# A change to a kernel

A Trainium2 kernel in raw Bass. Each change is traced through the code before it is run; then its result is given, and at the end why.

## The inputs

From the reference program:

~~~python
D_MODEL = 1024
BATCH = 1
SEQ = 512
DEPTH = 1
MEM_LEN = 256
EPS = 1e-6
POOL_WINDOWS = (2, 4, 8, 16)
POOL_GROUPS = len(POOL_WINDOWS)
POOL_GROUP_DIM = D_MODEL // 8
POOL_WIDTH = POOL_GROUPS * POOL_GROUP_DIM
MAX_WINDOW = max(POOL_WINDOWS)
SWA_HEAD_DIM = 64
SWA_HEADS = D_MODEL // SWA_HEAD_DIM
SWA_KV_HEADS = 2
SWA_GROUP = SWA_HEADS // SWA_KV_HEADS
SWA_WIDTH = SWA_HEADS * SWA_HEAD_DIM
SWA_KV_WIDTH = SWA_KV_HEADS * SWA_HEAD_DIM
WINDOW = 128
BLOCK = 128
ROPE_THETA = 10000.0
MEM_HEADS = 4
MEM_HEAD_DIM = D_MODEL // 8
MEM_WIDTH = MEM_HEADS * MEM_HEAD_DIM
N_BRANCHES = 3
IN_WIDTH = POOL_WIDTH + SWA_WIDTH + 2 * SWA_KV_WIDTH + MEM_WIDTH + N_BRANCHES * D_MODEL
PEER_HEADS = 8
N_KEYS = 128
N_EXPERTS = N_KEYS * N_KEYS
PEER_KEY_DIM = 256
PEER_HALF = PEER_KEY_DIM // 2
PEER_TOPK = 16
PEER_CHUNK = 128
NEG_INF = -1e30
kernel_name = "hybrid_pool_swa_mem_peer_block"
_drawn_inputs = setup_inputs
def setup_inputs(seed: int = 0) -> dict:
    key = jax.random.key(seed)
    ks = jax.random.split(key, 24)
    L, D = DEPTH, D_MODEL
    nrm = jax.random.normal
    x = nrm(ks[0], (BATCH, SEQ, D), jnp.float32)
    mem = nrm(ks[1], (BATCH, MEM_LEN, D), jnp.float32)
    positions = (jnp.arange(SEQ, dtype=jnp.int32)[None, :]
                 + jax.random.randint(ks[2], (BATCH, 1), 0, 1024, dtype=jnp.int32))
    return {
        "x": x,
        "mem": mem,
        "positions": positions,
        "norm1_g": 1.0 + 0.05 * nrm(ks[3], (L, D), jnp.float32),
        "mem_norm_g": 1.0 + 0.05 * nrm(ks[4], (L, D), jnp.float32),
        "w_in": nrm(ks[5], (L, D, IN_WIDTH), jnp.float32) * D ** -0.5,
        "w_pool": nrm(ks[6], (L, POOL_GROUPS, POOL_GROUP_DIM, POOL_GROUP_DIM), jnp.float32) * POOL_GROUP_DIM ** -0.5,
        "pool_scale": 1.0 + 0.1 * nrm(ks[7], (L, POOL_WIDTH), jnp.float32),
        "attn_sinks": 0.5 * nrm(ks[8], (L, SWA_HEADS), jnp.float32),
        "w_mem_kv": nrm(ks[9], (L, D, 2 * MEM_WIDTH), jnp.float32) * D ** -0.5,
        "w_branch_pool": nrm(ks[10], (L, POOL_WIDTH, D), jnp.float32) * POOL_WIDTH ** -0.5,
        "w_branch_swa": nrm(ks[11], (L, SWA_WIDTH, D), jnp.float32) * SWA_WIDTH ** -0.5,
        "w_branch_mem": nrm(ks[12], (L, MEM_WIDTH, D), jnp.float32) * MEM_WIDTH ** -0.5,
        "w_out": nrm(ks[13], (L, D, D), jnp.float32) * D ** -0.5,
        "norm2_g": 1.0 + 0.05 * nrm(ks[14], (L, D), jnp.float32),
        "peer_w_q": nrm(ks[15], (L, D, PEER_HEADS * PEER_KEY_DIM), jnp.float32) * D ** -0.5,
        "peer_sub_keys": nrm(ks[16], (L, PEER_HEADS, 2, N_KEYS, PEER_HALF), jnp.float32) * PEER_HALF ** -0.5,
        "peer_u": nrm(ks[17], (L, N_EXPERTS, D), jnp.float32) * D ** -0.5,
        "peer_v": nrm(ks[18], (L, N_EXPERTS, D), jnp.float32) * 0.5,
        "final_norm_g": 1.0 + 0.05 * nrm(ks[19], (D,), jnp.float32),
    }
def setup_inputs(seed=0):
    import zlib
    import numpy as np
    out = dict(_drawn_inputs(seed))
    spreads = {}
    factors = {'mem_norm_g': 3.722, 'attn_sinks': 8.0}
    for name, (base, spread) in spreads.items():
        noise = np.random.default_rng([zlib.crc32(name.encode()), seed]).standard_normal(out[name].shape)
        drawn = base * np.exp(spread * noise) if base else spread * noise
        out[name] = __import__('jax').numpy.asarray(drawn.astype(out[name].dtype))
    for name, factor in factors.items():
        out[name] = (out[name] * factor).astype(out[name].dtype)
    return out
~~~

## The kernel

This version passes the check below. Parts that the changes do not touch are left out, as marked.

~~~python
import math
from contextlib import ExitStack
import concourse.bass as bass
import numpy as np
from concourse import mybir
T, D, P = 512, 1024, 128
TT, KC = T // P, D // P
M = 256
MT = M // P
TD = T - P
DENSE = slice(P, T)
HEAD, WINDOW = 64, 128
POOL_WINDOWS = (2, 4, 8, 16)
PAD = max(POOL_WINDOWS)
PEER_H, TOPK, NKEYS = 8, 16, 128
HK = PEER_H * TOPK
NEXP = NKEYS * NKEYS
NI = NEXP // P
# ... lines 19 to 26 left out
S_U = S_PQ + 2 * PEER_H
S_EV = S_U + NI
CHUNKS = S_EV + NI
RAW = 4
Q_ORDER = [q // 2 + 4 * (q % 2) for q in range(8)]
R_KM, R_K, R_V, R_POOL, R_Q, R_QM, R_PQ, R_U = 0, 4, 5, 6, 10, 18, 22, 38
I_PLAIN, I_GATES = 60, 48
I_SPREAD = 2
I_TAIL = NI - I_PLAIN - I_GATES
TOK_I = TD // I_GATES
STAGE_T = 48
BLOCKS = TD // STAGE_T
PER = STAGE_T // TOK_I
GROUP = 8
SMALLS = 6
QUARTERED = 28
AHEAD = 6
SLOTS = 8
# ... lines 45 to 62 stand in the diff
    f32, f32r, f16, u32, i32 = (mybir.dt.float32, mybir.dt.float32r, mybir.dt.float16,
                                mybir.dt.uint32, mybir.dt.int32)
    ACT, ALU, AX = mybir.ActivationFunctionType, mybir.AluOpType, mybir.AxisListType
    with ExitStack() as ctx:
        arena_size = 212800
        arena = ctx.enter_context(nc.sbuf_tensor("arena", [P, arena_size], mybir.dt.uint8))
        arena_at = int(nc.sbuf_base) - arena_size
        assert arena_at % 32 == 0
        class Place:
            def __init__(self, at):
                self.at = at
            def __call__(self, name, shape, dt=f32):
                size = int(np.prod(shape)) * (2 if dt == f16 else 4)
                line = 512 if size % 512 == 0 else 64
                at = (arena_at + self.at + line - 1) // line * line
                t = nc.alloc_sbuf_tensor_at(name, [P] + list(shape), dt, offset=at)
                self.at = at - arena_at + size
                assert self.at <= arena_size, (name, self.at)
# ... lines 81 to 88 left out
        subkeys = keep("subkeys", [2 * PEER_H, NKEYS])
        abuf = Place(keep.at - 4 * 2 * PEER_H * NKEYS)("abuf", [4, TD])
# ... lines 91 to 95 left out
        iota_b = keep("iota_b", [NKEYS], f16)
        grid16 = keep("grid16", [TOPK, TOPK], f16)
# ... lines 98 to 109 left out
        front = keep.at
# ... lines 111 to 119 left out
        assert s.at <= y.at
        a = Place(y.at)
# ... lines 122 to 128 left out
        pos_i = Place(a.at)("pos_i", [T], i32)
        vT = Place(a.at + 4 * T)("vT", [T])
        qr = a("qr", [2, T])
        swp = a("swp", [T])
        k_rot = Place(a.at)("k_rot", [T])
        prob0 = a("prob0", [TT, 2, 2 * WINDOW])
        probT = a("probT", [2, T])
        g = Place(y.at)
# ... lines 137 to 140 left out
        p = Place(max(a.at, g.at))
# ... lines 142 to 146 left out
        prob1 = Place(max(a.at, g.at))("prob1", [TT, 2, 2 * WINDOW])
        assert TT * 2 * 2 * WINDOW * 4 <= p.at - max(a.at, g.at)
        prob = (prob0, prob1)
        r = Place(front)
        assert 4 * 4 * TD <= 4 * 2 * PEER_H * NKEYS
        IF = r("IF", [TT, HK])
        JF = r("JF", [TT, HK])
        FV = r("FV", [TT, HK])
        asel = r("asel", [HK])
        wsel = r("wsel", [HK])
        idx = r("idx", [2, HK], u32)
        x2n = Place(r.at)("x2n", [TT, D])
        gain2 = Place(r.at + 4 * TT * D)("gain2", [D])
        rows = r("rows", [SLOTS, D])
        late = r.at
        assert late <= y.at
        sc = r("sc", [2 * PEER_H, NKEYS])
        chosen = Place(r.at)("chosen", [2, PEER_H, TOPK, TOPK], f16)
        cand = r("cand", [PEER_H, TOPK * TOPK])
        cand2 = r("cand2", [PEER_H, TOPK * TOPK])
        top = r("top", [TT, 2 * PEER_H, TOPK])
        topi = r("topi", [TT, 2 * PEER_H, TOPK], u32)
        rest = r("rest", [EARLY, NKEYS])
        top2 = r("top2", [2, PEER_H * TOPK, 2], f16)
        fin = r("fin", [PEER_H, TOPK])
        fpos = r("fpos", [HK], u32)
        fsel = r("fsel", [2, HK], u32)
        fsel2 = r("fsel2", [2, HK], f16)
        first_id = r("first_id", [HK])
        scur2 = cand2
        qs = r("qs", [2, T])
# ... lines 178 to 188 stand in the diff
        a_in = v("a_in", [8, TD])
        g_in = v("g_in", [2, BLOCKS, GROUP, STAGE_T])
        wf = v("wf", [2, TD])
        wT_hi = v("wT_hi", [2, TD], f32r)
        wT_lo = v("wT_lo", [2, TD], f32r)
        gfin = v("gfin", [D])
        junk = v("junk", [D])
        both01 = ctx.enter_context(nc.psum_tensor("both01", [P, 1024], f32))
        bank = [both01[:, 0:512], both01[:, 512:1024]]
        bank += [ctx.enter_context(nc.psum_tensor(f"bank{b}", [P, 512], f32)) for b in range(2, 8)]
        def mem_scores(u, n):
            return bank[2 + 2 * (u % 2) + n // 2][:, n % 2 * M:(n % 2 + 1) * M]
        def sem(name):
            return ctx.enter_context(nc.semaphore(name))
        raw_loaded = [sem(f"raw_loaded{i}") for i in range(RAW)]
        hi_ready, lo_ready, chunk_used = sem("hi_ready"), sem("lo_ready"), sem("chunk_used")
        value_lo_ready = sem("value_lo_ready")
        proj_read = sem("proj_read")
# ... lines 207 to 232 left out
        a_stored = [sem("a_stored0"), sem("a_stored1")]
# ... lines 234 to 238 left out
        gathered = [sem(f"gathered{i}") for i in range(SLOTS)]
# ... lines 240 to 253 left out
        def _(sp):
            stream = dram["stream"]
            a_rows = dram["a"]
            g_rows = dram["g"]
            def load(n, slot, fresh=False, value=None):
                if value is not None:
                    sp.wait_ge(value_lo_ready, value)
                elif not fresh:
                    sp.wait_ge(lo_ready, n - RAW + 1)
                sp.dma_start(raw[:, slot, :], stream[bass.ds(n, 1), :, :].rearrange("n p c -> p (n c)")
                             ).then_inc(raw_loaded[slot], 16)
            sp.dma_start(mem_sb[:, 0, :], dram["mem"][0:P, :]).then_inc(mem_loaded, 16)
            for n in range(2):
                load(n, n, fresh=True)
            for t in range(TT):
                sp.dma_start(x_sb[:, t, :], dram["x"][t * P:(t + 1) * P, :]).then_inc(x_loaded[t], 16)
            for n in range(2, RAW):
                load(n, n, fresh=True)
            smalls = [(pscale[:, :], dram["pscale"]),
                      (wpool[:, :, :], dram["wpool"]), (sinks[:, :], dram["sinks"].broadcast_to([P, 16])),
                      (freq[:, :], dram["freq"]), (pos_i[:, :], dram["positions"].broadcast_to([P, T])),
                      (subkeys[:, :, :], dram["subkeys"])]
            assert len(smalls) == SMALLS
            for dst, src in smalls:
                sp.dma_start(dst, src).then_inc(small_loaded, 16)
            first_u = S_U + AHEAD
            assert first_u % RAW == 0
            with sp.Fori(RAW, S_OUT // RAW * RAW + RAW + 1, RAW) as n0:
                for k in range(RAW):
                    load(n0 + k, k)
            sp.wait_ge(chunk_used, S_OUT)
            sp.dma_start(gain2[:, :], dram["gain2"].broadcast_to([P, D])).then_inc(gain2_loaded, 16)
# ... lines 286 to 296 stand in the diff
                sp.dma_start(g_rows[piece * q:(piece + 1) * q, :, bass.ds(block, 1), :].rearrange(
                                 "g j b c -> j g (b c)"),
                             gstage[:, half, rows, :].rearrange("j (g i) t -> j g (i t)", i=GROUP)
                             ).then_inc(g_stored[half], 16)
# ... lines 301 to 314 stand in the diff
                        if k < 4:
                            store_g(b0 + (half - 1), 1 - half, k)
            gate_block(0, 0, first=True)
            gate_block(0, 1)
            with sp.Fori(2, BLOCKS - 1, 2) as b0:
                for half in range(2):
                    gate_block(b0, half)
            def reload_a(j0, dj, fresh=False):
                slot = dj % 4
                if not fresh:
                    sp.wait_ge(weighted, j0 * 2 + (2 * dj - 6))
                sp.dma_start(a_in[:, 2 * slot:2 * slot + 2, :].rearrange("p n c -> p (n c)"),
                             a_rows[bass.ds(j0 + dj, 1), :, :].rearrange("n p c -> p (n c)")
                             ).then_inc(a_loaded[slot], 16)
            def reload_g(group, slot, done=None):
                if done is not None:
                    sp.wait_ge(weighted, done)
                sp.dma_start(g_in[:, slot, :, :, :].rearrange("j b i t -> j (b i t)"),
                             g_rows[bass.ds(group, 1), :, :, :].rearrange("g j b c -> j (g b c)")
                             ).then_inc(g_loaded[slot], 16)
            for k in range(I_TAIL):
# ... lines 336 to 343 stand in the diff
                    store_g(BLOCKS - 1, 1, k)
                if k == I_TAIL - 3:
                    for half in range(2):
                        sp.wait_ge(g_stored[half], 16 * 4 * BLOCKS // 2)
                    reload_g(0, 0)
                    for j in range(4):
                        if j < 2:
                            sp.wait_ge(a_stored[j], 32)
                        reload_a(0, j, fresh=True)
            for parity in range(2):
                sp.wait_ge(a_stored[parity], 16 * NI // 4)
            sp.dma_start(gfin[:, :], dram["gfin"].broadcast_to([P, D])).then_inc(gfin_loaded, 16)
            nxt = first_u + NI
            left = CHUNKS - nxt
            def value_step(j0, k, more=True, again=True):
                if more:
                    load(j0 * 2 + (nxt + k), (nxt + k) % RAW, value=j0 * 2 + (nxt + k - RAW + 1 - S_EV))
                if k % 2 and again:
                    reload_a(j0, k // 2 + 4)
# ... lines 363 to 368 left out
            with sp.Fori(1, NI // 16 - 1) as b0:
                for k in range(16):
                    if k % 8 == 0:
                        reload_g(b0 * 2 + (k // 8 + 1), (k // 8 + 1) % 2, done=b0 * 16 + k)
                    value_step(b0 * 8, k)
            for k in range(16):
                i = NI - 16 + k
                if k == 0:
                    reload_g(NI // GROUP - 1, 1, done=i)
                value_step((NI - 16) // 2, k, more=i < left, again=i // 2 + 4 < NI // 2)
            for t in range(TT):
                sp.wait_ge(final_ready, t + 1)
                sp.dma_start(out[t * P:(t + 1) * P, :], x_sb[:, t, :]).then_inc(out_stored, 16)
            sp.wait_ge(out_stored, 16 * TT)
        @block.gpsimd
        def _(pool):
# ... lines 385 to 396 left out
            pool.iota(iota_b[:, :], pattern=[[1, NKEYS]], base=0, channel_multiplier=0,
# ... lines 398 to 402 left out
            def low(n, k, pieces=1):
                pool.wait_ge(hi_ready, n + 1)
                for at in range(0, D, D // pieces):
                    cols = slice(at, at + D // pieces)
# ... lines 407 to 409 left out
            with pool.Fori(0, QUARTERED - RAW + 1, RAW) as n0:
                for k in range(RAW):
                    low(n0 + k, k, pieces=4)
            with pool.Fori(QUARTERED, S_U // RAW * RAW - RAW + 1, RAW) as n0:
# ... lines 414 to 417 left out
            table = dram["stream"].rearrange("n p c -> (n p) c")
            def gather(g):
                if g == 0:
                    pool.wait_ge(ids_ready, 1)
                if g >= SLOTS:
                    pool.wait_ge(dotted, g - SLOTS + 1)
                pool.indirect_dma_start(rows[:, g % SLOTS, :], None, table,
                                        bass.IndirectOffsetOnAxis(idx[:, g // HK, g % HK:g % HK + 1], 0)
                                        ).then_inc(gathered[g % SLOTS], 16)
            g = 0
            for c in range(2 * NI):
                if c < NI:
                    low(S_U + c, S_U + c)
                while g < 2 * HK and gather_after(g) <= c:
# ... lines 432 to 434 left out
        def _(pe):
# ... lines 436 to 462 left out
            def project(n, rn, rhs, cols=T, strict=False, before=None):
                chunk(n)
                if strict:
                    pe.wait_ge(proj_read, rn)
                elif rn >= 2:
                    pe.wait_ge(proj_read, rn - 1)
# ... lines 469 to 506 left out
            def turn_values():
                pe.wait_ge(proj_read, R_V + 1)
# ... lines 509 to 589 left out
            for u in range(4):
                pe.wait_ge(proj_read, R_QM + u + 1)
# ... lines 592 to 604 left out
            with pe.Fori(0, KC - 2 + 1, 2) as c0:
# ... lines 606 to 650 left out
            def queries(c0, dc, before=None):
                rn = R_PQ + dc
                chunk(c0 + (S_PQ + dc))
                pe.wait_ge(proj_read, c0 + (rn - 1))
                product(bank[rn % 2][:, :], (S_PQ + dc) % 2, hT, before=before)
            def sub_scores(c0, dc):
                b = dc % 2
                pe.wait_ge(proj_read, c0 + (R_PQ + dc + 1))
                pe.wait_ge(sub_read, c0 + (dc + 1))
                for t in range(TT):
                    last = pe.matmul(bank[2 + b][:, t * P:(t + 1) * P], qs[:, b, t * P:(t + 1) * P],
                                     subkeys[:, bass.ds(c0 + dc, 1), :], start=True, stop=True)
                last.then_inc(sub_done, 1)
            queries(0, 0, before=next_turn)
            with pe.Fori(0, 2 * PEER_H - 3, 2) as c0:
# ... lines 666 to 671 left out
            def experts(i0, di):
                n, rn = S_U + di, R_U + di
                pe.wait_ge(proj_read, rn - 1 + i0)
                dense_product(bank[6 + rn % 2][:, 0:TD], n + i0, n % 2)
            with pe.Fori(0, I_PLAIN - I_SPREAD - 2 + 1, 2) as i0:
                for di in range(2):
                    experts(i0, di)
            pe.wait_ge(sub_read, 2 * PEER_H + 2)
            pe.wait_ge(retrieved, 1)
            for j, src in enumerate((IF, JF, FV)):
                for t in range(1, TT):
                    last = pe.transpose(bank[2 + j][:, (t - 1) * P:t * P], src[:, t, :], ident[:, :])
                last.then_inc(spread, 1)
            for di in range(I_SPREAD):
                experts(I_PLAIN - I_SPREAD, di)
            pe.wait_ge(spread_read, 1)
            with pe.Fori(0, I_GATES - 2 + 1, 2) as i0:
                for di in range(2):
                    experts(i0 + I_PLAIN, di)
                    for b in range(2):
                        pe.wait_ge(gate_read, i0 * 2 + (2 * di + b + 1))
                        if b == 0:
                            pe.wait_ge(hot_ready, i0 + (di + 1))
# ... lines 695 to 701 stand in the diff
                for di in range(2):
                    experts(i0, di)
            pe.wait_ge(gate_read, 2 * I_GATES + 2)
            def weigh(i0, di, first=False, final=False):
                n, slot = S_EV + di, di % 2
                assert S_EV % 2 == 0
                def both(t, lhs, w, start=False, stop=False):
                    for half in range(2):
                        last = pe.matmul(bank[2 * t + half][:, :], lhs[:, slot, (t - 1) * P:t * P],
                                         w[:, slot, half * 512:(half + 1) * 512], start=start, stop=stop)
                    return last
                pe.wait_ge(hi_ready, n + i0 + 1)
                pe.wait_ge(weighted_hi, i0 + (di + 1))
                for t in range(1, TT):
                    if first and t == TT - 1:
                        pe.wait_ge(proj_read, R_U + NI)
                    both(t, wT_hi, w_hi, start=first)
                pe.wait_ge(weighted_lo, i0 + (di + 1))
                if not final:
                    for t in range(1, TT):
                        both(t, wT_lo, w_hi)
                    pe.wait_ge(value_lo_ready, i0 + (di + 1))
                    for t in range(1, TT):
                        last = both(t, wT_hi, w_lo)
                else:
                    pe.wait_ge(value_lo_ready, i0 + (di + 1))
                    for t in range(1, TT):
                        both(t, wT_lo, w_hi)
                        last = both(t, wT_hi, w_lo, stop=True)
# ... lines 731 to 735 left out
            with pe.Fori(2, NI - 2 - 2 + 1, 2) as i0:
                for di in range(2):
                    weigh(i0, di)
            for i in range(NI - 2, NI):
                weigh(0, i, final=(i == NI - 1))
        @block.scalar
        def _(act):
            step = Steps(act, act_step)
            act.dma_start(mem_sb[:, 1, :], dram["mem"][P:2 * P, :]).then_inc(mem_loaded, 16)
            act.dma_start(gains[:, :, :], dram["gains"]).then_inc(gains_loaded, 16)
# ... lines 746 to 777 left out
            for h in range(4):
# ... lines 779 to 783 left out
                act.activation(kmT[:, h, :], bank[(R_KM + h) % 2][:, 0:M], ACT.Copy).then_inc(proj_read, 1)
# ... lines 785 to 809 left out
            act.wait_ge(proj_read, R_K + 1)
            act.activation(vT[:, :], bank[R_V % 2][:, :], ACT.Copy).then_inc(proj_read, 1)
# ... lines 812 to 839 left out
            def next_q(n, ahead=True):
# ... lines 841 to 844 left out
                else:
                    act.wait_ge(chunk_used, S_Q + n + 2)
                    act.activation(qr[:, (n + 1) % 2, :], bank[0][:, :], ACT.Copy).then_inc(proj_read, 1)
# ... lines 848 to 890 left out
            with act.Fori(0, KC - 4 + 1, 4) as c0:
                for dc in range(4):
# ... lines 893 to 896 left out
                            act.wait_ge(branch_read, c0 * 3 + (3 * dc + 3))
                        if q < 3:
                            act.wait_ge(chunk_used, c0 * GATE_CHUNKS + (base + 1))
                            act.activation(sg[:, q, :], bank[q][:, :], ACT.Sigmoid).then_inc(gated, 1)
                    act.wait_ge(merged, c0 + (dc + 1))
                    act.activation(mg_hi[:, bass.ds(c0 + dc, 1), :], part[:, 0:1, :], ACT.Copy).then_inc(merged_hi, 1)
            for k in range(KC - 1):
                split(S_OUT + k + 2)
            for t in range(TT):
                act.wait_ge(x2_ready, t + 1)
                deviation(x2n, x_sb, t, t)
            split(S_OUT + KC - 1 + 2)
            for k in range(KC):
                turn_high(2, 2 * KC, k)
            with act.Fori(0, 2 * PEER_H - 4 + 1, 4) as c0:
                for dc in range(4):
                    base = S_PQ + dc
# ... lines 914 to 920 stand in the diff
                if not (isinstance(i0, int) and i0 + di < 4):
                    if di % 2 == 0:
# ... lines 923 to 937 stand in the diff
                    if not first:
# ... lines 939 to 945 stand in the diff
                            act.activation(gstage[:, half, :, t0:t0 + TOK_I // 2].rearrange("p i t -> p t i"),
                                           bank[2 + b][:, :].rearrange("p (t i) -> p t i", i=NKEYS),
                                           ACT.Copy, scale=1.0 / GATE_SCALE).then_inc(gate_read, 1)
            gates_out(0, first=True)
            with act.Fori(1, BLOCKS // 2) as b0:
                gates_out(b0)
# ... lines 952 to 964 stand in the diff
                    split(S_EV + di + 2, loop=i0)
            with act.Fori(0, GELU_I - 4 + 1, 4) as i0:
                weigh_four(i0)
            act.wait_ge(dotted, HK)
            act.activation(asel[:, :], asel[:, :], ACT.Gelu_apprx_tanh).then_inc(selected, 1)
            with act.Fori(GELU_I, NI - 4 - 4 + 1, 4) as i0:
                weigh_four(i0)
            for i in range(NI - 4, NI - 1):
                weigh_high(0, i + 1)
                if i < NI - 2:
                    split(S_EV + i + 2)
            for t in range(TT):
                act.wait_ge(x3_ready, t + 1)
                step(act.activation(junk[:, :], x_sb[:, t, :], ACT.Square, accum_out=ssum[:, t:t + 1]))
                act.activation(std[:, t:t + 1], ssum[:, t:t + 1], ACT.Sqrt, scale=1.0 / D,
                               bias=eps[:, :]).then_inc(final_std, 1)
        @block.vector
        def _(dve):
# ... lines 983 to 1036 left out
            def rotate_bank(j, rn, dst):
                dve.wait_ge(swapped, j + 1)
                dve.tensor_tensor(dst, bank[rn % 2 if j < 3 else 0][:, :], cosT[:, :], ALU.mult).then_inc(proj_read, 1)
# ... lines 1040 to 1045 left out
            def window(gi):
                dve.wait_ge(chunk_used, S_POOL + gi + 1)
                if gi == 0:
                    dve.wait_ge(proj_read, R_V + 1)
                if gi >= 1:
                    dve.wait_ge(pooled, gi)
                dve.tensor_copy(sA[:, PAD:], bank[(R_POOL + gi) % 2][:, :]).then_inc(proj_read, 1)
                dve.wait_ge(proj_read, R_POOL + gi + 1)
# ... lines 1054 to 1082 left out
            for u in range(8):
# ... lines 1084 to 1087 left out
                for b in range(4):
                    j, h = b // 2, b % 2
                    dve.wait_ge(scored, 4 * u + b + 1)
                    seen = mask[:, :, :] if j == 0 else mask[:, 1:2, :].broadcast_to([P, 2, 2 * WINDOW])
# ... lines 1092 to 1103 left out
                snk = sinks[:, 2 * u:2 * u + 2].unsqueeze(1).broadcast_to([P, TT, 2])
# ... lines 1105 to 1108 left out
                if u < 7:
                    dve.wait_ge(proj_read, R_Q + u + 2)
# ... lines 1111 to 1141 left out
            with dve.Fori(0, KC) as c:
# ... lines 1143 to 1151 left out
                dve.tensor_tensor(mg_lo[:, bass.ds(c, 1), :], part[:, 0:1, :],
                                  mg_hi[:, bass.ds(c, 1), :].bitcast(f32), ALU.subtract).then_inc(merged_lo, 1)
# ... lines 1154 to 1191 left out
                key_tops(c)
            dve.wait_ge(proj_read, R_U)
            dve.wait_ge(gain2_loaded, 16)
            dve.tensor_tensor(both01[:, :], x2n[:, 0, :], gain2[:, :], ALU.mult)
            key_tops(2 * PEER_H - 1)
            dve.wait_ge(sub_read, 2 * PEER_H + 2)
            hrow = lambda buf, h: buf[:, h, :]
            s1 = lambda buf, c: buf[:, c // 2, c % 2 * NKEYS:(c % 2 + 1) * NKEYS]
            all2 = "p h (a b) -> p h a b"
            def expert_dot(k0, dk):
                slot = dk % SLOTS
                dve.wait_ge(gathered[slot], k0 * (16 // SLOTS) + (dk // SLOTS + 1) * 16)
                dve.scalar_tensor_tensor(out=rows[:, slot, :], in0=rows[:, slot, :], scalar=1.0, in1=both01[:, :],
                                         op0=ALU.mult, op1=ALU.mult, accum_out=asel[:, bass.ds(k0 + dk, 1)]
                                         ).then_inc(dotted, 1)
            work, dots = -DOT_LEAD, None
            def spend(us):
                nonlocal work, dots
                if dots is not None:
                    work += us
                    if work >= dots * DOT_EVERY and dots < GATE_DOTS0:
                        expert_dot(0, dots)
                        dots += 1
            def best(src, spare, vals, inds, us):
                for s_, v_ in zip(src, vals):
                    dve.max(v_[:, 0:8], s_)
                    spend(us)
                dve.drain()
                for s_, z_, v_, i_ in zip(src, spare, vals, inds):
                    dve.max_index(i_[:, 0:8], v_[:, 0:8], s_)
                    dve.match_replace(z_, v_[:, 0:8], s_, BELOW)
                    spend(2 * us)
                dve.drain()
                for z_, v_ in zip(spare, vals):
                    dve.max(v_[:, 8:16], z_)
                    spend(us)
                dve.drain()
                for z_, v_, i_ in zip(spare, vals, inds):
                    dve.max_index(i_[:, 8:16], v_[:, 8:16], z_)
                    spend(us)
                dve.drain()
            grid = [P, PEER_H, TOPK, TOPK]
            pick4 = cand[:, :, :].rearrange(all2, a=TOPK)
            both_q = [P, 2 * PEER_H, TOPK, TOPK]
            by_two = [P, 2 * PEER_H * TOPK, TOPK // 2, 2]
            picked = chosen[:, :, :, :, :].rearrange("p q h a k -> p (q h) a k")
            def retrieve(t):
                if t >= EARLY:
                    best([sc[:, c, :] for c in range(2 * PEER_H)], [s1(cand2, c) for c in range(2 * PEER_H)],
                         [top[:, t, c, :] for c in range(2 * PEER_H)],
                         [topi[:, t, c, :] for c in range(2 * PEER_H)], 0.3)
                tops = top[:, t, :, :].rearrange("p (h q) k -> p h q k", q=2)
                ids = topi[:, t, :, :].rearrange("p (h q) k -> p h q k", q=2)
                for q in range(2):
                    dve.tensor_copy(top2[:, q, :, :].rearrange("p (h a) e -> p h a e", a=TOPK),
# ... lines 1247 to 1259 stand in the diff
                dve.tensor_copy(fsel2[:, :, :], fsel[:, :, :])
                spend(2.5)
                dve.drain()
# ... lines 1263 to 1286 stand in the diff
                dve.drain()
                dve.tensor_tensor(idx[:, q, :], first_id[:, :], JF[:, 0, :], ALU.add)
                dve.drain()
            dve.sem_inc(ids_ready, 1)
            dots = 0
            for t in range(1, TT):
                retrieve(t)
            dve.drain().then_inc(shifted, 1)
            for k in range(dots, GATE_DOTS0):
                expert_dot(0, k)
            dve.wait_ge(exp_final, 1)
            rows3 = FV[:, :, :].rearrange("p t (h k) -> p (t h) k", k=TOPK)
            step(dve.reduce_sum(gsm[:, :], rows3, AX.X))
            step(dve.reciprocal(gsm[:, :], gsm[:, :]))
            dve.tensor_tensor(rows3, rows3, gsm[:, :].unsqueeze(2).broadcast_to([P, TT * PEER_H, TOPK]),
                              ALU.mult).then_inc(retrieved, 1)
# ... lines 1303 to 1331 stand in the diff
                one_hots(0, di, GATE_DOTS0 + di, first=(di < 2))
# ... lines 1333 to 1339 stand in the diff
                    dve.wait_ge(a_loaded[di // 2 % 4], i0 * 2 + (di // 8 + 1) * 16)
                if di % GROUP == 0:
                    dve.wait_ge(g_loaded[di // GROUP], i0 + 16)
                if not first:
                    dve.wait_ge(chunk_used, i0 + (S_EV + di - 1))
                tiles = "p (b t) -> p b t"
                dve.tensor_tensor(wf[:, di % 2, :].rearrange(tiles, b=BLOCKS),
                                  a_in[:, di % 8, :].rearrange(tiles, b=BLOCKS),
                                  g_in[:, di // GROUP, :, di % GROUP, :], ALU.mult).then_inc(weighted, 1)
                dve.wait_ge(hi_ready, i0 + (S_EV + di + 1))
                if first:
                    dve.wait_ge(chunk_used, S_EV + di - 1)
                dve.tensor_tensor(w_lo[:, di % 2, :], raw[:, (S_EV + di) % RAW, :], w_hi[:, di % 2, :].bitcast(f32),
                                  ALU.subtract).then_inc(value_lo_ready, 1)
                dve.wait_ge(weighted_hi, i0 + (di + 1))
                dve.tensor_tensor(wT_lo[:, di % 2, :], wf[:, di % 2, :], wT_hi[:, di % 2, :].bitcast(f32),
                                  ALU.subtract).then_inc(weighted_lo, 1)
            def value_dot(k):
                g = HK + k
                slot = g % SLOTS
                dve.wait_ge(gathered[slot], (g // SLOTS + 1) * 16)
                dve.wait_ge(dotted, g)
                if k == 0:
                    last = dve.tensor_scalar(both01[:, :], rows[:, slot, :], wsel[:, 0:1], None, ALU.mult)
                else:
# ... lines 1365 to 1378 stand in the diff
            dve.wait_ge(dotted, 2 * HK)
            dve.tensor_tensor(x_sb[:, 0, :], x_sb[:, 0, :], both01[:, :], ALU.add).then_inc(x3_ready, 1)
            for t in range(1, TT):
                if t < TT - 1:
                    dve.wait_ge(summed, TT - 1 + t)
                else:
                    dve.wait_ge(chunk_used, CHUNKS)
                for half in range(2):
                    cols = slice(half * 512, (half + 1) * 512)
                    last = dve.tensor_tensor(x_sb[:, t, cols], x_sb[:, t, cols], bank[2 * t + half][:, :], ALU.add)
                last.then_inc(x3_ready, 1)
            for t in range(TT):
                dve.wait_ge(final_std, t + 1)
                step(dve.reciprocal(rstd[:, t:t + 1], std[:, t:t + 1]))
                dve.scalar_tensor_tensor(out=x_sb[:, t, :], in0=x_sb[:, t, :], scalar=rstd[:, t:t + 1],
                                         in1=gfin[:, :], op0=ALU.mult, op1=ALU.mult).then_inc(final_ready, 1)
def layout(inputs):
# ... lines 1396 to 1423 left out
    u = f("peer_u")[0].reshape(NI, P, KC, P).transpose(0, 3, 2, 1).reshape(NI, P, D)
    stream = np.concatenate([np.stack(chunks), u, f("peer_v")[0].reshape(NI, P, D),
                             f("peer_u")[0].reshape(NI, P, D)], axis=0)
    assert stream.shape == (CHUNKS + NI, P, D)
# ... lines 1428 to 1432 left out
    return {
# ... lines 1434 to 1439 left out
        "subkeys": f("peer_sub_keys")[0].reshape(2 * PEER_H, NKEYS, P).transpose(2, 0, 1),
# ... lines 1441 to 1443 left out
def kernel(**inputs):
# ... lines 1445 to 1447 left out
    arrays, dram = {}, {}
    for name, a in layout(inputs).items():
        arrays[name] = np.ascontiguousarray(a)
        dram[name] = nc.dram_tensor(name, arrays[name].shape, mybir.dt.from_np(arrays[name].dtype),
                                    kind="ExternalInput").ap()
    for name, shape in (("a", (NI // 2, P, 2 * TD)),
                        ("g", (NI // GROUP, P, BLOCKS, GROUP * STAGE_T))):
        dram[name] = nc.dram_tensor(name + "_rows", shape, mybir.dt.float32, kind="Internal").ap()
    out = nc.dram_tensor("out", (T, D), mybir.dt.float32, kind="ExternalOutput").ap()
    build(nc, dram, out)
    r = _run(nc, [arrays], core_ids=[0])
    return r.results[0]["out"].reshape(1, T, D)
~~~

## The check

Each version is built for the chip and then run in the instruction-level simulator with its race detector on. The run must end, and the outputs must be finite and agree with the reference within bounds. A version can fail by a data race, a semaphore race, a deadlock, NaN or inf, wrong values, a read of memory that it has not written, or a refusal by the build. The simulator fills memory that was never written with NaN and refuses most reads of bytes that still belong to an earlier tile. The race detector takes semaphore waits and drains, with what follows from them, as order. Queue order serves between TensorE's matmuls and transposes, except in the row-tile case below; on another engine it does not order a compute instruction's write after an earlier compute instruction's read, whatever the distance. It also counts as data races, when nothing orders them, two engines on one PSUM bank and 32-partition quadrant, reads included; two matmuls from different row tiles of one tiling mode into one bank and quadrant; and two Pool instructions in which different Q7 cores both read or both write the same 16 partitions, the cores being counted from each operand's start partition. A wait on an engine's compute instruction covers its earlier compute instructions. Most reads of SBUF or PSUM bytes last written under another tensor's name are refused, padding included.

## Change 1, to the kernel above

~~~diff
--- before.py
+++ after.py
@@ -45,18 +45,20 @@
 GATE_DOTS0 = 48
 TAIL_DOTS0 = GATE_DOTS0 + I_GATES
 EARLY = TT - 1
-DOT_LEAD, DOT_EVERY = 16, 2.6
-GELU_I = 4
+DOT_LEAD, DOT_EVERY = 12, 2.75
+LEFT_DOTS, GELU_I = 12, 8
 GATHER_C = 12
 def late_dots(i):
-    return min(2 * HK, HK + max(0, i - GELU_I + 1) * 16 // 15)
+    if i < GELU_I:
+        return min(HK, HK - LEFT_DOTS + (i + 1) * 3 // 2)
+    return min(2 * HK, HK + (i - GELU_I + 1) * 16 // 15)
 def gather_after(g):
     if g < GATE_DOTS0 + SLOTS:
-        return GATHER_C + max(0, g - 2) * 11 // 12
+        return GATHER_C + max(0, g - 2) * 14 // 15
     if g < TAIL_DOTS0 + SLOTS:
         return I_PLAIN + g - GATE_DOTS0 - SLOTS + 2
     if g < HK:
-        return I_PLAIN + I_GATES + 2 + (g - TAIL_DOTS0 - SLOTS) * 3 // 4
+        return I_PLAIN + I_GATES + 2 + (g - TAIL_DOTS0 - SLOTS) * 5 // 6
     return NI - 4 + next(i for i in range(NI) if late_dots(i) > g)
 GATE_PARTS, GATE_SCALE = 2, 2.0 ** 15
 def build(nc, dram, out):
@@ -178,11 +180,9 @@
         o = Place(late)
         GT = o("GT", [TD])
         gsm = o("gsm", [TT * PEER_H])
-        I2 = o("I2", [TD, 2], f16)
-        J2 = o("J2", [TD, 2], f16)
+        IJ2 = o("IJ2", [I_GATES, 2, TOK_I, 2], f16)
         G2 = o("G2", [GATE_PARTS, TD, 2], f16)
-        eqI = o("eqI", [2, TOK_I, NKEYS], f16)
-        ohJ = o("ohJ", [2, TOK_I, NKEYS], f16)
+        hotIJ = o("hotIJ", [2, 2, TOK_I, NKEYS], f16)
         ohI = o("ohI", [2, GATE_PARTS, TOK_I, NKEYS], f16)
         gstage = o("gstage", [2, NKEYS, STAGE_T])
         v = Place(late)
@@ -286,11 +286,6 @@
             with sp.Fori(S_OUT // RAW * RAW + 2 * RAW, first_u - RAW + 1, RAW) as n0:
                 for k in range(RAW):
                     load(n0 + k, k)
-            def store_a(j0, dj):
-                sp.wait_ge(proj_read, j0 * 2 + (R_U + 2 + 2 * dj))
-                sp.dma_start(a_rows[bass.ds(j0 + dj, 1), :, :].rearrange("n p c -> p (n c)"),
-                             abuf[:, 2 * (dj % 2):2 * (dj % 2) + 2, :].rearrange("p n c -> p (n c)")
-                             ).then_inc(a_stored[dj % 2], 16)
             def store_g(block, half, piece):
                 q = NI // GROUP // 4
                 rows = slice(piece * q * GROUP, (piece + 1) * q * GROUP)
@@ -301,14 +296,10 @@
             with sp.Fori(0, I_PLAIN // 2 - 2 + 1, 2) as j0:
                 for k in range(RAW):
                     load(j0 * 2 + (first_u + k), (first_u + k) % RAW)
-                    if k % 2:
-                        store_a(j0, k // 2)
             def gate_block(b0, half, first=False):
                 for k in range(PER):
                     at = I_PLAIN + half * PER + k
                     load(b0 * PER + (first_u + at), (first_u + at) % RAW)
-                    if k % 2:
-                        store_a(b0 * (PER // 2), at // 2)
                     if not first:
                         if k == 0:
                             sp.wait_ge(gate_read, b0 * (2 * PER) + (half * 2 * PER + 2))
@@ -336,8 +327,6 @@
                 at = I_PLAIN + I_GATES + k
                 early = first_u + at - RAW + 1 - S_EV
                 load(first_u + at, (first_u + at) % RAW, value=early if early > 0 else None)
-                if k % 2:
-                    store_a(0, at // 2)
                 if k == 0:
                     sp.wait_ge(gate_read, BLOCKS * 2 * PER + 2)
                 if k < 4:
@@ -695,7 +684,7 @@
                         for tk in range(TOK_I // 2):
                             at = b * (TOK_I // 2) + tk
                             for q in range(GATE_PARTS):
-                                last = pe.matmul(bank[2 + b][:, tk * P:(tk + 1) * P], ohJ[:, di, at, :],
+                                last = pe.matmul(bank[2 + b][:, tk * P:(tk + 1) * P], hotIJ[:, di, 1, at, :],
                                                  ohI[:, di, q, at, :], start=(q == 0), stop=(q == GATE_PARTS - 1))
                         last.then_inc(gate_mm, 1)
             with pe.Fori(I_PLAIN + I_GATES, NI - 1, 2) as i0:
@@ -914,7 +903,7 @@
                     act.wait_ge(chunk_used, base + 1 + c0)
                     split(base + 2, loop=c0)
                     act.activation(qs[:, dc % 2, :], bank[(R_PQ + dc) % 2][:, :], ACT.Copy).then_inc(proj_read, 1)
-            def gelu(i0, di):
+            def gelu(i0, di, j0):
                 base = S_U + di
                 split(base + 2, loop=i0)
                 act.wait_ge(chunk_used, base + 1 + i0)
@@ -923,15 +912,21 @@
                         act.wait_ge(a_stored[di % 4 // 2], (i0 + di // 4 * 4) * 4)
                 act.activation(abuf[:, di % 4, :], bank[6 + (R_U + di) % 2][:, 0:TD],
                                ACT.Gelu_apprx_tanh).then_inc(proj_read, 1)
+                if di % 2:
+                    at = di % 4 // 2
+                    act.wait_ge(proj_read, i0 + (R_U + di + 1))
+                    act.dma_start(dram["a"][bass.ds(j0 + di // 2, 1), :, :].rearrange("n p c -> p (n c)"),
+                                  abuf[:, 2 * at:2 * at + 2, :].rearrange("p n c -> p (n c)")
+                                  ).then_inc(a_stored[at], 16)
             for i in range(4):
-                gelu(0, i)
-            with act.Fori(4, I_PLAIN - 12 + 1, 4) as i0:
+                gelu(0, i, 0)
+            with act.Fori(2, (I_PLAIN - 12) // 2 + 1, 2) as j0:
                 for di in range(4):
-                    gelu(i0, di)
+                    gelu(j0 * 2, di, j0)
             act.wait_ge(shifted, 1)
             act.activation(FV[:, :, :], FV[:, :, :], ACT.Exp).then_inc(exp_final, 1)
             for di in range(8):
-                gelu(I_PLAIN - 8, di)
+                gelu(I_PLAIN - 8, di, (I_PLAIN - 8) // 2)
             act.sem_inc(gate_read, 2)
             def gates_out(b0, first=False):
                 for half in range(2):
@@ -939,7 +934,7 @@
                         act.wait_ge(g_stored[half], b0 * (4 * 16))
                     for k in range(PER):
                         di = half * PER + k
-                        gelu(b0 * (2 * PER) + I_PLAIN, di)
+                        gelu(b0 * (2 * PER) + I_PLAIN, di, b0 * PER + I_PLAIN // 2)
                         for b in range(2):
                             act.wait_ge(gate_mm, b0 * (4 * PER) + (2 * di + b + 1))
                             t0 = k * TOK_I + b * TOK_I // 2
@@ -952,13 +947,13 @@
             def weigh_high(i0, di):
                 act.wait_ge(weighted, i0 + (di + 1))
                 act.activation(wT_hi[:, di % 2, :], wf[:, di % 2, :], ACT.Copy).then_inc(weighted_hi, 1)
-            with act.Fori(I_PLAIN + I_GATES, NI - 7, 4) as i0:
+            with act.Fori((I_PLAIN + I_GATES) // 2, (NI - 8) // 2 + 1, 2) as j0:
                 for di in range(4):
-                    gelu(i0, di)
+                    gelu(j0 * 2, di, j0)
             for di in range(4):
                 if di == 3:
                     weigh_high(0, 0)
-                gelu(NI - 4, di)
+                gelu(NI - 4, di, (NI - 4) // 2)
             def weigh_four(i0):
                 for di in range(4):
                     weigh_high(i0, di + 1)
@@ -1247,13 +1242,14 @@
                                     ids[:, :, q, :].unsqueeze(3).broadcast_to([P, PEER_H, TOPK, 2]))
                 dve.tensor_tensor(pick4, tops[:, :, 0, :].unsqueeze(3).broadcast_to(grid),
                                   tops[:, :, 1, :].unsqueeze(2).broadcast_to(grid), ALU.add)
-                spend(3.1)
+                spend(4.0)
                 dve.drain()
                 best([hrow(cand, h) for h in range(PEER_H)], [hrow(cand2, h) for h in range(PEER_H)],
                      [hrow(fin, h) for h in range(PEER_H)],
                      [fpos[:, h * TOPK:(h + 1) * TOPK] for h in range(PEER_H)], 0.43)
                 dve.tensor_tensor(FV[:, t, :].rearrange("p (h k) -> p h k", h=PEER_H), fin[:, :, :],
                                   fin[:, :, 0:1].broadcast_to([P, PEER_H, TOPK]), ALU.subtract)
+                spend(1.4)
                 dve.tensor_scalar(fsel[:, 0, :], fpos[:, :], 4, None, ALU.logical_shift_right)
                 dve.tensor_scalar(fsel[:, 1, :], fpos[:, :], TOPK - 1, None, ALU.bitwise_and)
                 dve.drain()
@@ -1263,24 +1259,24 @@
                 dve.tensor_tensor(picked, fsel2[:, :, :].rearrange("p q (h k) -> p (q h) k", k=TOPK).unsqueeze(2)
                                   .broadcast_to(both_q),
                                   grid16[:, :, :].unsqueeze(1).broadcast_to(both_q), ALU.is_equal)
-                spend(2.4)
+                spend(4.0)
                 dve.drain()
                 pairs2 = chosen[:, :, :, :, :].rearrange("p q h a (k e) -> p (q h a) k e", e=2)
                 dve.tensor_tensor(pairs2, pairs2,
                                   top2[:, :, :, :].rearrange("p q n e -> p (q n) e").unsqueeze(2).broadcast_to(by_two),
                                   ALU.mult)
-                spend(2.4)
+                spend(4.0)
                 dve.drain()
                 for left in (8, 4, 2):
                     dve.tensor_tensor(picked[:, :, 0:left, :], picked[:, :, 0:left, :], picked[:, :, left:2 * left, :],
                                       ALU.add)
-                    spend(0.2 * left)
+                    spend(0.4 * left)
                     dve.drain()
                 for q, dst in ((0, IF), (1, JF)):
                     dve.tensor_tensor(dst[:, t, :].rearrange("p (h k) -> p h k", k=TOPK),
                                       chosen[:, q, :, 0, :], chosen[:, q, :, 1, :], ALU.add)
                 dve.drain()
-                spend(0.6)
+                spend(2.5)
             retrieve(0)
             for q, first_row in enumerate((CHUNKS * P, S_EV * P)):
                 dve.tensor_scalar(first_id[:, :], IF[:, 0, :], float(P), float(first_row), ALU.mult, ALU.add)
@@ -1303,29 +1299,33 @@
             dve.wait_ge(spread, 3)
             def pairs(src):
                 return src.unsqueeze(2).broadcast_to([P, TD, 2])
-            dve.tensor_copy(I2[:, :, :], pairs(bank[2][:, 0:TD]))
-            dve.tensor_copy(J2[:, :, :], pairs(bank[3][:, 0:TD]))
+            for q in range(2):
+                dve.tensor_copy(IJ2[:, :, q, :, :],
+                                bank[2 + q][:, 0:TD].rearrange("p (s t) -> p s t", t=TOK_I).unsqueeze(3).broadcast_to(
+                                    [P, I_GATES, TOK_I, 2]))
             dve.tensor_scalar(G2[:, 0, :, :], pairs(bank[4][:, 0:TD]), GATE_SCALE, None, ALU.mult)
             dve.tensor_scalar(GT[:, :], bank[4][:, 0:TD], GATE_SCALE, None, ALU.mult).then_inc(spread_read, 1)
             dve.wait_ge(spread_read, 1)
             step(dve.tensor_tensor(GT[:, :], GT[:, :], G2[:, 0, :, 0], ALU.subtract))
             step(dve.tensor_copy(G2[:, 1, :, :], pairs(GT[:, :])))
             keys = [P, TOK_I, NKEYS // 2, 2]
-            ramp = iota_b[:, :].rearrange("p (n e) -> p n e", e=2).unsqueeze(1).broadcast_to(keys)
+            both = [P, 2 * TOK_I, NKEYS // 2, 2]
+            ramp = iota_b[:, :].rearrange("p (n e) -> p n e", e=2).unsqueeze(1).broadcast_to(both)
             wide = "p t (n e) -> p t n e"
             def one_hots(i0, di, dot, first=False):
                 toks = bass.ds(i0 * TOK_I + di * TOK_I, TOK_I)
                 def over_keys(src):
                     return src.unsqueeze(2).broadcast_to(keys)
-                dve.tensor_tensor(eqI[:, di % 2, :, :].rearrange(wide, e=2), ramp, over_keys(I2[:, toks, :]), ALU.is_equal)
-                expert_dot(i0, dot)
                 if not first:
                     dve.wait_ge(gate_mm, i0 * 2 + (2 * di - 2))
-                dve.tensor_tensor(ohJ[:, di % 2, :, :].rearrange(wide, e=2), ramp, over_keys(J2[:, toks, :]), ALU.is_equal)
+                dve.tensor_tensor(hotIJ[:, di % 2, :, :, :].rearrange("p q t (n e) -> p (q t) n e", e=2), ramp,
+                                  IJ2[:, bass.ds(i0 + di, 1), :, :, :].rearrange("p s q t e -> p (s q t) e")
+                                  .unsqueeze(2).broadcast_to(both), ALU.is_equal)
+                expert_dot(i0, dot)
                 dve.drain()
                 for q in range(GATE_PARTS):
                     last = dve.tensor_tensor(ohI[:, di % 2, q, :, :].rearrange(wide, e=2),
-                                             eqI[:, di % 2, :, :].rearrange(wide, e=2),
+                                             hotIJ[:, di % 2, 0, :, :].rearrange(wide, e=2),
                                              over_keys(G2[:, q, toks, :]), ALU.mult)
                 last.then_inc(hot_ready, 1)
             for di in range(SLOTS):
@@ -1333,7 +1333,7 @@
             with dve.Fori(SLOTS, I_GATES - SLOTS + 1, SLOTS) as i0:
                 for di in range(SLOTS):
                     one_hots(i0, di, GATE_DOTS0 + di)
-            for k in range(TAIL_DOTS0, HK):
+            for k in range(TAIL_DOTS0, HK - LEFT_DOTS):
                 expert_dot(0, k)
             def weigh(i0, di, first=False):
                 if di % 2 == 0:
@@ -1365,14 +1365,17 @@
                     last = dve.scalar_tensor_tensor(out=both01[:, :], in0=rows[:, slot, :], scalar=wsel[:, k:k + 1],
                                                     in1=both01[:, :], op0=ALU.mult, op1=ALU.add)
                 last.then_inc(dotted, 1)
-            dots = HK
+            dots = HK - LEFT_DOTS
             for i in range(NI):
                 weigh(i // 16 * 16, i % 16, first=(i < 2))
                 if i == GELU_I:
                     dve.wait_ge(selected, 1)
                     step(dve.tensor_tensor(wsel[:, :], asel[:, :], FV[:, 0, :], ALU.mult))
                 while dots < late_dots(i):
-                    value_dot(dots - HK)
+                    if dots < HK:
+                        expert_dot(0, dots)
+                    else:
+                        value_dot(dots - HK)
                     dots += 1
             assert dots == 2 * HK
             dve.wait_ge(gfin_loaded, 16)
~~~

### Trace

1. The hunks in order.
   - Constants: `DOT_LEAD, DOT_EVERY = 12, 2.75`, `LEFT_DOTS, GELU_I = 12, 8`, new `late_dots`, new slopes in `gather_after`.
   - Buffers: I2 and J2 become IJ2; eqI and ohJ become hotIJ.
   - SP: `store_a` and its three calls go.
   - PE: the stationary gate operand is `hotIJ[:, di, 1, at, :]`.
   - ACT: `gelu` gets `j0` and issues the abuf store; its loops count pairs.
   - DVE: larger `spend` amounts, one compare for both one-hots, 12 expert dots moved into the value loop.

2. Space and shapes. I2 plus J2 held 2·384·2·2 = 3072 bytes; IJ2 holds 48·2·8·2·2 = 3072. hotIJ is 2·2·8·128·2 = 8192, as eqI plus ohJ were. IJ2 is written by `tensor_copy` from banks 2 and 3 under its own name. What `step(...)` does is in unseen code, but `dve.wait_ge(spread_read, 1)` follows those writes, and that increment comes from a later DVE instruction.

3. Can hotIJ be overwritten while it is read? For trip di the wait is `gate_mm >= i0*2 + 2*di - 2`. At di = 2 this is 2, so both products of trip 0 are done and PE has finished slot 0. DVE's own earlier read of half 0 precedes `hot_ready`, which PE waited on. The drain before the ohI products covers the new write. No race here.

4. The store on ACT. For odd di it waits `proj_read >= i0 + R_U + di + 1`, the same number that SP used (di = 1: R_U + 2). ACT is the incrementer, so the activation has landed before the DMA starts. Reuse: gelu 4 waits `a_stored[0] >= 16`, gelu 124 waits 496 = 31·16. The sum is 32·16 = 512 per parity, which SP waits for before going on. Loops: `Fori(2, 25, 2)` gives i0 = 4..48, `Fori(54, 61, 2)` gives 108..120. Pairs sharing a semaphore never overlap, since the next store on it follows the wait for the previous one.

5. SP loses the `proj_read` waits. Its loads still wait on `lo_ready` or `value_lo_ready`. The reloads into memory shared with the gate buffers still follow the last `gate_read` wait and both `g_stored` waits. The gate_read chain leads back through gate_mm and hot_ready to PE and DVE. Closed.

6. The late dots. `late_dots(0) = 117`, 1 gives 119, 6 gives 126, 7 gives 116 + 12 = 128. So all expert dots are issued before weigh 8. ACT runs weigh_four at 0 and 4, making wT_hi up to index 8, then waits `dotted >= HK`; DVE reached that at i = 7. At i = 127, 120·16//15 = 128 gives 256, so the assert holds. The late gathers: g = 124 comes at c = 126 and needs dot 116, after weigh 0, which needs U chunk 126, whose `low` is already issued. g = 125 comes at c = 127 and needs dot 117, after weigh 1, which needs U chunk 127, also issued. No cycle at that end.

7. The early dots and gathers. Pool does `low(S_U + c, ...)` first and then the gathers with `gather_after(g) <= c`. For g below 56 the new value is 12 + (g-2)·14//15:
   - g = 2: 12.
   - g = 46: 44·14//15 = 41, so 53.
   - g = 47: 45·14//15 = 42, so 54.
   Old g = 47 gave 12 + 41 = 53. Question: can dot 47 be issued while Pool is unable to pass `low(S_U + 54)`?

8. How far Pool may go before `shifted`. `low` begins `pool.wait_ge(hi_ready, n + 1)`. ACT makes the high halves by `split(base + 2, ...)` in gelu. Before `act.wait_ge(shifted, 1)` it runs gelu 0..3 and 4..51. The last of these is split(S_U + 53). The body of split is left out, but the readers fix its count: chunk n needs `hi_ready >= n + 1`. Thus hi_ready stops at S_U + 54, and low(S_U + 53) passes while low(S_U + 54) needs S_U + 55, supplied by gelu 52. Gelu 52 stands after the wait on `shifted`.

9. Which dots precede `shifted`? `dve.drain().then_inc(shifted, 1)` follows retrieve(1..3). Count the spends of one retrieve: 4.0; best over 8 heads at 0.43, five units each, 17.2; then 1.4, 2.5, 4.0, 4.0, 0.4·(8+4+2) = 5.6, 2.5. That is 41.2. Only t = 3 meets `t >= EARLY` and adds 16·5·0.3 = 24. The total is 3·41.2 + 24 = 147.6; with the lead of -12, work ends at 135.6. Retrieve(0) does not count, since `dots` is None.

10. Each spend issues at most one dot, so lag has to be followed. The short spends of `best` let the count catch up. In retrieve(3), work after the second best is 135.6 - 20.0 = 115.6. Dot 42 has threshold 115.5, so next is dot 43 at 118.25.
   - spend 1.4: 117.0, none.
   - spend 2.5: 119.5, dot 43.
   - spend 4.0: 123.5, dot 44 (121.0).
   - spend 4.0: 127.5, dot 45 (123.75).
   - spend 3.2: 130.7, dot 46 (126.5).
   - spend 1.6: 132.3, dot 47 (129.25).
   If rounding held dot 42 back, it would go at 117.0 and the rest would be the same. So dot 47 is issued inside retrieve(3), before `shifted`.

11. Follow it. `expert_dot(0, 47)` has slot 7 and waits `gathered[7] >= (5+1)*16 = 96`, the sixth gather in that slot, g = 47. Pool issues it only after low(S_U + 54), which waits for hi_ready S_U + 55. ACT makes that only after `shifted`. DVE increments `shifted` only after dot 47. The cycle is DVE, Pool, ACT, DVE, and no timing breaks it. Dot 46 needs only c = 53 and passes.

12. Did the old values have this cycle? The old spend per retrieve was 31.0, giving 93 + 24 - 16 = 101 of work at 2.6 per dot. That stops near dot 38, whose gather stands at c = 45. The remaining dots were after `shifted`, where ACT goes on.

13. Ranking. The renamed buffers, moved stores and late dots close by the lines above. The three-engine cycle at dot 47 is certain on every schedule and comes before the gate phase. The forecast is a deadlock, with DVE held at `gathered[7]`, Pool at `hi_ready` and ACT at `shifted`.

Verdict before the run: it deadlocks (chance of passing: 4 in 100).

### Result

The version deadlocked.

~~~text
DeadlockException: Deadlock detected!
simulate(): machine quiescent with 8 timeline(s) still parked — deadlock:
  Core 0: ACT waits for DVE, DVE waits for PL, PL waits for ACT.
  The program has branches, so an instruction said to be still to come may never run.
  Core 0: ACT is stuck at I-5507 (Activation, kernel.py:927): shifted (Sem154) is 0 and must be >= 1. DVE I-7651 (Drain, just before kernel.py:1295) would add 1, but comes 7 instructions after I-7644, where DVE is stuck.
  Core 0: DVE is stuck at I-7644 (TensorScalarPtr, kernel.py:1199): gathered7 (Sem183) is 80 and must be >= 96. PL I-1281 (DMACopy, kernel.py:413) would add 16, but comes 2 instructions after I-1277, where PL is stuck; 26 more instructions would add to it.
  Core 0: PL is stuck at I-1277 (TensorTensor, kernel.py:396): hi_ready (Sem104) is 144 and must be >= 145. ACT I-5510 (Activation, kernel.py:740) would add 1, but comes 2 instructions after I-5507, where ACT is stuck; 49 more instructions would add to it.
  Core 0: PE is stuck at I-4221 (RegisterAlu, just before kernel.py:442): proj_read (Sem108) is 90 and must be >= 91. ACT I-5513 (Activation, kernel.py:913) would add 1, but comes 5 instructions after I-5507, where ACT is stuck; 39 more instructions would add to it.
  Core 0: SP is stuck at I-9379 (FusedRegOps, just before kernel.py:263): lo_ready (Sem105) is 144 and must be >= 145. PL I-1277 (TensorTensor, kernel.py:396) would add 1, but PL is stuck at it; 73 more instructions would add t
~~~

## Trying a fix

Step 11 found it: `gathered7` stays at 80, `hi_ready` at 144, `shifted` at 0. Slope 13//14 puts gather 47 at c = 53. The same slip: gather 124 at c = 126 needs dot 116, behind weigh 0, whose reloads follow SP's wait for low(S_U + 127). It must reach c = 127.

~~~diff
--- before.py
+++ after.py
@@ -55,9 +55,9 @@
 def gather_after(g):
     if g < GATE_DOTS0 + SLOTS:
-        return GATHER_C + max(0, g - 2) * 14 // 15
+        return GATHER_C + max(0, g - 2) * 13 // 14
     if g < TAIL_DOTS0 + SLOTS:
         return I_PLAIN + g - GATE_DOTS0 - SLOTS + 2
     if g < HK:
-        return I_PLAIN + I_GATES + 2 + (g - TAIL_DOTS0 - SLOTS) * 5 // 6
+        return I_PLAIN + I_GATES + 2 + (g - TAIL_DOTS0 - SLOTS) * 6 // 7
     return NI - 4 + next(i for i in range(NI) if late_dots(i) > g)
 GATE_PARTS, GATE_SCALE = 2, 2.0 ** 15
~~~

45·13//14 = 41 puts gather 47 at 53, and GATE_DOTS0 stops the early dots there. 20·6//7 = 17 puts gather 124 at 127, after the last `low`; gather 123, at 126, needs only dot 115, issued before weigh 0. The order stays monotone, 127 at 129 and 128 at 132. No buffer changes. The remaining risk is a race in the merged one-hots, the ACT stores or the late dots, which the first deadlock would have hidden. Chance of passing: 88 in 100.

The patched version passed the check.

The run confirms that the patched version ends and passes; it was not run on a chip. It cures the fault: both gathers leave their cycles, and no wait is added or loosened. It takes back a little of the first new slope and carries the second a little further from the old 3//4; no gather moves by more than one chunk. The bound `dots < GATE_DOTS0` in `spend` was another place for dot 47. The second hunk's need was not tested alone.

## Why change 1 failed

The rule comes from the code and the first run: an engine's later instructions do not run past its unmet wait. An expert dot placed before a one-time increment therefore needs a gather that Pool reaches without that increment.

Before the change the early work came to 101, so dots stopped at 38. The remaining early dots followed the drain, where ACT goes on.

The same rule holds at the other end: a gather that needs a dot behind a weigh must not stand before a `low` that the weigh's reloads need. Before the change all expert dots preceded the weigh loop, so gather 124, then at c = 125, met no such wait. No run showed this second cycle; it rests on the lines.

By the code a chip would hang as well, since these are real waits; not run there. The Trainium skill's page on debugging hangs lists unsatisfiable semaphore waits as a cause.

The trace in hindsight. The forecast was right, by the real cause. Steps 7 to 11 decided it; their 54, 135.6 and 129.25 recount correctly.

Step 6 is false: "No cycle at that end". It checks that the U chunks' `low` is issued, but leaves out the reloads that weigh 0 needs. `reload_g(0, 0)` comes at k = 17, after a load with at = 125. There `early` is 6 + 125 - 4 + 1 - 128 = 0, so the load waits for `lo_ready` S_U + 128, which Pool, held at gather 124, cannot supply. The patched version has this cycle no longer. Step 13's late dots that "close by the lines above" repeats the error.

Step 8 inferred split's count from its readers. The message agrees: with ACT at `shifted`, `hi_ready` is one short of what Pool waits for.

To carry over. When a change moves work earlier or later among engines that wait on one another, find the last item each engine can reach before every one-time wait, and follow the waits through all engines, the loading queue included. Test both ends of each new schedule formula.
